# A change to a kernel

A Trainium2 kernel in Tile. Each change is traced through the code before it is run; then its result is given, and at the end why.

## The inputs

From the reference program:

~~~python
D_MODEL = 1024
BATCH = 1
SEQ = 2048
DEPTH = 2
N_META = 16
BLOCK = 128
META_PAD = BLOCK - N_META
HEAD_DIM = 64
ROPE_THETA = 10000.0
NORM_EPS = 1e-6
NEG_INF = -1e30
SWA_HEADS = D_MODEL // (2 * HEAD_DIM)
SWA_KV_HEADS = SWA_HEADS // 4
SWA_GROUP = SWA_HEADS // SWA_KV_HEADS
SWA_WINDOW = 128
SWA_WIDTH = SWA_HEADS * HEAD_DIM
SWA_KV_WIDTH = SWA_KV_HEADS * HEAD_DIM
CONV_CHANNELS = D_MODEL // 2
CONV_WIDTH = 31
CONV_LN_EPS = 1e-5
SB_HEADS = D_MODEL // HEAD_DIM
SB_WIDTH = SB_HEADS * HEAD_DIM
AB_SPLITS = (SWA_WIDTH, SWA_KV_WIDTH, SWA_KV_WIDTH, SWA_WIDTH, 2 * CONV_CHANNELS, CONV_CHANNELS)
AB_IN = sum(AB_SPLITS)
AB_MIX = SWA_WIDTH + CONV_CHANNELS
SB_SPLITS = (SB_WIDTH, SB_WIDTH, SB_WIDTH, SB_WIDTH)
SB_IN = sum(SB_SPLITS)
N_EVEN = (DEPTH + 1) // 2
N_ODD = DEPTH // 2
kernel_name = "hybrid_swa_conformer_stickbreaking_trunk"
_drawn_inputs = setup_inputs
def setup_inputs(seed: int = 0) -> dict:
    key = jax.random.key(seed)
    ks = jax.random.split(key, 16)
    f32 = jnp.float32
    nrm = lambda k, s: jax.random.normal(k, s, dtype=f32)
    return {
        "x": nrm(ks[0], (BATCH, SEQ, D_MODEL)),
        "meta_tokens": nrm(ks[1], (N_META, D_MODEL)),
        "ab_pre_norm": 1.0 + 0.05 * nrm(ks[2], (N_EVEN, D_MODEL)),
        "ab_w_in": nrm(ks[3], (N_EVEN, D_MODEL, AB_IN)) * D_MODEL ** -0.5,
        "ab_sinks": nrm(ks[4], (N_EVEN, SWA_HEADS)),
        "ab_conv_w": nrm(ks[5], (N_EVEN, CONV_WIDTH, CONV_CHANNELS)) * CONV_WIDTH ** -0.5,
        "ab_conv_b": 0.02 * nrm(ks[6], (N_EVEN, CONV_CHANNELS)),
        "ab_conv_ln_g": 1.0 + 0.05 * nrm(ks[7], (N_EVEN, CONV_CHANNELS)),
        "ab_conv_ln_b": 0.02 * nrm(ks[8], (N_EVEN, CONV_CHANNELS)),
        "ab_w_pw2": nrm(ks[9], (N_EVEN, CONV_CHANNELS, CONV_CHANNELS)) * CONV_CHANNELS ** -0.5,
        "ab_w_out": nrm(ks[10], (N_EVEN, AB_MIX, D_MODEL)) * AB_MIX ** -0.5,
        "ab_post_norm": 1.0 + 0.05 * nrm(ks[11], (N_EVEN, D_MODEL)),
        "sb_pre_norm": 1.0 + 0.05 * nrm(ks[12], (N_ODD, D_MODEL)),
        "sb_w_in": nrm(ks[13], (N_ODD, D_MODEL, SB_IN)) * D_MODEL ** -0.5,
        "sb_w_out": nrm(ks[14], (N_ODD, SB_WIDTH, D_MODEL)) * SB_WIDTH ** -0.5,
        "sb_post_norm": 1.0 + 0.05 * nrm(ks[15], (N_ODD, D_MODEL)),
    }
def setup_inputs(seed=0):
    import zlib
    import numpy as np
    out = dict(_drawn_inputs(seed))
    spreads = {}
    factors = {'ab_sinks': 8.0, 'ab_conv_ln_b': 3.337}
    for name, (base, spread) in spreads.items():
        noise = np.random.default_rng([zlib.crc32(name.encode()), seed]).standard_normal(out[name].shape)
        drawn = base * np.exp(spread * noise) if base else spread * noise
        out[name] = __import__('jax').numpy.asarray(drawn.astype(out[name].dtype))
    for name, factor in factors.items():
        out[name] = (out[name] * factor).astype(out[name].dtype)
    return out
~~~

## The kernel

This version passes the check below. Parts that the changes do not touch are left out, as marked.

~~~python
from contextlib import ExitStack, nullcontext
from itertools import cycle
import numpy as np
import concourse.bass as bass
import concourse.tile as tile
from concourse import mybir
from concourse.masks import make_identity
F32 = mybir.dt.float32
F32R = mybir.dt.float32r
I32 = mybir.dt.int32
AF = mybir.ActivationFunctionType
ALU = mybir.AluOpType
PSUM = bass.MemoryType.PSUM
DRAM = bass.MemoryType.DRAM
P = 128
D = 1024
KB = D // P
SEQ = 2048
NM = 16
T = SEQ + NM
HD = 64
NT = SEQ // P
HALF = 32
CW = 31
NQ = 4
NPR = 8
NB0 = 22
SBH = 16
LAG = 3
NE = 6
PRE0 = 1
PRE1 = 3
HTAGS = (("raw", "wh", "wl", "wh", "wl"), ("raw", "wh", "wl", "wh", "wl"))
HP = 0
LW = 600.0
EB = 3
NEPS = 1e-6
LEPS = 1e-5
NEG = -1e30
MAGIC = 0x5F3759DF
SUBS = [[(0, 272), (272, 384), (656, 384)], [(1040, 512), (1552, 512)]]
def tok0(t):
    return 0 if t == 0 else NM + (t - 1) * P
def toks(t):
    return NM if t == 0 else P
def interleave_min(main, fill):
    interleave(fill, main)
def interleave(main, fill):
    tm = sum(w for w, _ in main) or 1.0
    tf = sum(w for w, _ in fill)
    m = f = 0.0
    fill = list(fill)
    i = 0
    for w, fn in main:
        fn()
        m += w
        while i < len(fill) and f + fill[i][0] * 0.5 <= m / tm * tf:
            f += fill[i][0]
            fill[i][1]()
# ... lines 60 to 62 left out
class Trunk:
    def __init__(self, tc, a):
        self.tc, self.nc, self.a = tc, tc.nc, a
    def rsqrt(self, pool, out, src, scale, eps, n, eng=None):
        nc = self.nc
        e = eng or nc.vector
        m = pool.tile([P, n], F32, tag="rs_m", name="rs_m")
        t = pool.tile([P, n], F32, tag="rs_t", name="rs_t")
        e.tensor_scalar(m, src, scale, eps, ALU.mult, ALU.add)
        nc.vector.tensor_scalar(out.bitcast(I32), m.bitcast(I32), -0.5, float(MAGIC), ALU.mult, ALU.add)
        for _ in range(3):
            e.tensor_tensor(t, out, out, ALU.mult)
            if e is nc.vector:
                e.scalar_tensor_tensor(t, t, -0.5, m, ALU.mult, ALU.mult)
                e.scalar_tensor_tensor(out, t, 1.5, out, ALU.add, ALU.mult)
            else:
                e.tensor_tensor(t, t, m, ALU.mult)
                e.tensor_scalar(t, t, -0.5, 1.5, ALU.mult, ALU.add)
                e.tensor_tensor(out, out, t, ALU.mult)
    def split(self, hi, lo, src):
        self.nc.gpsimd.tensor_scalar(hi, src, 1.0, 0.0, ALU.mult, ALU.add)
        self.nc.vector.tensor_tensor(lo, src, hi, ALU.subtract)
    def mv(self, out, src):
        self.nc.sync.dma_start(out.bitcast(F32), src.bitcast(F32))
    def mm3(self, out, sh, sl, mh, ml, first, last):
        mm = self.nc.tensor.matmul
        mm(out, sh, mh, start=first, stop=False)
        mm(out, sh, ml, start=False, stop=False)
        mm(out, sl, mh, start=False, stop=last)
    def dram(self, name, shape, dt):
        if name not in self.drams:
            self.drams[name] = self.dp.tile(shape, dt, name=name)
        return self.drams[name]
    def bcast(self, pool, src, name):
        t = pool.tile([P, D], F32, name=name)
        self.nc.sync.dma_start(t, src.partition_broadcast(P))
        return t
    def hsrc(self, t):
        return self.a["meta"] if t == 0 else self.a["x"][(t - 1) * P : t * P, :]
    def pool(self, stack, name, bufs, **k):
        return stack.enter_context(self.tc.tile_pool(name=name, bufs=bufs, reuse_waits="tile", **k))
    def consts(self, ctx):
        cp = self.pool(ctx, "cp", 1, side="left")
        self.ident = cp.tile([P, P], F32, name="ident")
        make_identity(self.nc, self.ident)
        self.h1 = self.dram("h1", [T, D], F32)
        self.hT1 = self.dram("hT1", [P, KB, T], F32)
        self.pj, self.pz, self.pt, self.pav = (self.pool(ctx, n, b, space=PSUM) for n, b in (("pj", 2), ("pz", 3), ("pt", 2), ("pav", 1)))
    def bank(self, which, name):
        pool = getattr(self, which)
        return pool.tile([P, 512], F32, tag=which, name=name)
    def transpose_to(self, xs, n, hi, lo=None):
        nc = self.nc
        for g in range(2):
            pt = self.bank("pz", "tp").rearrange("p (k q) -> p k q", k=4)
            for k in range(4):
                kk = 4 * g + k
                nc.tensor.transpose(pt[:, k, :n], xs[:n, kk * P : kk * P + P], self.ident[:n, :n])
            nc.scalar.copy(hi[:, 4 * g : 4 * g + 4], pt[:, :, :n])
            if lo is not None:
                nc.vector.tensor_tensor(lo[:, 4 * g : 4 * g + 4], pt[:, :, :n], hi[:, 4 * g : 4 * g + 4], ALU.subtract)
    def layer0(self, after=None):
        tc, nc, a = self.tc, self.nc, self.a
        HALO = CW - 1
# ... lines 127 to 134 left out
        wsl = self.dram("wsl", [NB0, P, KB, P], F32R)
        left, right = ExitStack(), ExitStack()
        c0, w2, w3 = (self.pool(left, n, b, side="left") for n, b in (("c0", 1), ("w2", 2), ("w3", 3)))
        masks = []
        for i, n in ((0, NM), (1, NM + P), (2, NM + 2 * P)):
            m = c0.tile([P, n], F32, name=f"mask{i}")
            masks.append(m)
        cv = c0.tile([P, 3, 4], F32, name="cv")
        nsink = c0.tile([P, 8], F32, name="nsink")
        zv = c0.tile([P, 4, P], F32, name="zv")
        pwd = [self.dram(f"pw{i}d", [2, P, KB, P], F32R) for i in "hl"]
        pww = self.pool(left, "pww", 2, side="left")
        big = self.pool(right, "hT", 2, side="right")
        early = right.enter_context(ExitStack())
        s1c, s1, s3 = (self.pool(early, n, b, side="right") for n, b in (("s1c", 1), ("s1", 2), ("s3", 3)))
        gpre = self.bcast(s1c, a["pre0"], "gpre")
        cw = s1c.tile([P, 4, CW], F32, name="cw")
        uh = s1c.tile([P, 4, HALO], F32, name="uh")
        def chunk(c):
            t_lo, t_hi = (0, 5) if c == 0 else (1 + 4 * c, 5 + 4 * c)
            tiles = list(range(t_lo, t_hi))
            return tiles, tok0(t_lo), sum(toks(t) for t in tiles)
        hts = {}
        wo = []
        def wout_half():
            wo.append([big.tile([P, KB, 528], F32R, tag=f"hT{i}", name=f"wo{i}").rearrange("p a b -> p (a b)")[:, : 4 * D].rearrange("p (k d) -> p k d", k=4) for i in "hl"])
        def wout_part(pool, tag, k, hi):
            raw = pool.tile([P, D], F32, tag=tag, name="rawo0")
            nc.sync.dma_start(raw, a["w_out0"][:, k])
            h, l = (w[:, k % 4] for w in wo[k // 4])
            hi(h, raw)
            nc.vector.tensor_tensor(l, raw, h, ALU.subtract)
        def prep(c, t, eng=nc.gpsimd):
            tiles, base, TC = chunk(c)
            if c not in hts:
                hts[c] = tuple(big.tile([P, KB, 528], F32R, tag=f"hT{i}", name=f"hT{i}") for i in "hl")
            hTh, hTl = hts[c]
            n, o = toks(t), tok0(t) - base
            ss = s1.tile([P, 1], F32, tag="ss", name="ss")
            rstd = s1.tile([P, 1], F32, tag="rstd", name="rstd")
            xt = s1.tile([P, D], F32, tag="xt", name="xt")
            nc.sync.dma_start(xt[:n], self.hsrc(t))
            xs = s3.tile([P, D], F32, tag="xs", name="xs")
            if n < P:
                nc.vector.memset(ss, 1.0)
            nc.scalar.activation(xs[:n], xt[:n], AF.Square, accum_out=ss[:n])
            self.rsqrt(s1, rstd, ss, 1.0 / D, NEPS, 1, eng)
            nc.vector.scalar_tensor_tensor(xs[:n], xt[:n], rstd[:n], gpre[:n], ALU.mult, ALU.mult)
            self.transpose_to(xs, n, hTh[:, :, o : o + n], hTl[:, :, o : o + n])
        def stage1(c):
            tiles, base, TC = chunk(c)
            subs = [(0, 272), (272, 256)] if c == 0 else [(0, 512)]
            bg = []
            steps = []
            st = {}
            def run_bg(n):
                for _ in range(min(n, len(bg))):
                    bg.pop(0)()
            def start():
                st["ctab"] = ctab = s1c.tile([P, 528], F32, tag="ctab", name="ctab")
                st["stab"] = stab = s1c.tile([P, 528], F32, tag="stab", name="stab")
                nc.sync.dma_start(ctab[:, :TC], a["ctab"][:, base : base + TC])
                nc.sync.dma_start(stab[:, :TC], a["stab"][:, base : base + TC])
                st["h"], st["l"] = hts.pop(c)
            steps.append((0.0, start))
            def proj(m, evac):
                wh = pww.tile([P, KB, P], F32R, tag="wh", name="wh")
                wl = pww.tile([P, KB, P], F32R, tag="wl", name="wl")
                if c == 0:
                    raw = s3.tile([P, KB, P], F32, tag="xs", name="raw")
                    nc.sync.dma_start(raw, a["w_in0"][m])
                    self.split(wh, wl, raw)
                    self.mv(wsh[m], wh)
                    self.mv(wsl[m], wl)
                else:
                    self.mv(wh, wsh[m])
                    self.mv(wl, wsl[m])
                for s0, sn in subs:
                    ps = self.bank("pj", "pj")
                    for k in range(KB):
                        self.mm3(ps[:, :sn], wh[:, k], wl[:, k], st["h"][:, k, s0 : s0 + sn], st["l"][:, k, s0 : s0 + sn], k == 0, k == KB - 1)
                    evac(ps[:, :sn], s0, sn)
            def conv(j, u, y):
                def first():
                    nc.vector.tensor_scalar(y[:, :TC], u[:, :TC], cw[:, j, 0:1], cv[:, 0, j : j + 1], ALU.mult, ALU.add)
                def tap(w):
                    return lambda: nc.vector.scalar_tensor_tensor(y[:, :TC], u[:, w : w + TC], cw[:, j, w : w + 1], y[:, :TC], ALU.mult, ALU.add)
                bg.append(first)
                bg.extend(tap(w) for w in range(1, CW))
                bg.append(lambda: nc.sync.dma_start(yd[j, :, base : base + TC], y[:, :TC]))
            def glu_b(j):
                sg = s1.tile([P, 528], F32, tag="sg", name="sg")
                st["sg"] = sg
                proj(14 + j, lambda ps, s0, sn: nc.scalar.activation(sg[:, s0 : s0 + sn], ps, AF.Sigmoid))
                run_bg(CB)
            def glu_a(j):
                sg = st["sg"]
                u = s1.tile([P, HALO + 528], F32, tag="u", name="u")
                y = s1.tile([P, 528], F32, tag="y", name="y")
                nc.gpsimd.tensor_scalar(u[:, :HALO], uh[:, j], 1.0, 0.0, ALU.mult, ALU.add)
                proj(10 + j, lambda ps, s0, sn: nc.vector.tensor_tensor(u[:, HALO + s0 : HALO + s0 + sn], ps, sg[:, s0 : s0 + sn], ALU.mult))
                nc.gpsimd.tensor_scalar(uh[:, j], u[:, TC : TC + HALO], 1.0, 0.0, ALU.mult, ALU.add)
                conv(j, u, y)
                run_bg(CB)
            def rope(m, dst):
                qr = s1.tile([P, 528], F32, tag="qr", name="qr")
                qs = s1.tile([P, 528], F32, tag="qs", name="qs")
                proj(m, lambda ps, s0, sn: nc.scalar.copy(qr[:, s0 : s0 + sn], ps))
                for b in range(4):
                    nc.sync.dma_start(qs[b * 32 : b * 32 + 32, :TC], qr[(b ^ 1) * 32 : (b ^ 1) * 32 + 32, :TC])
                nc.vector.tensor_tensor(qr[:, :TC], qr[:, :TC], st["ctab"][:, :TC], ALU.mult)
                nc.vector.tensor_tensor(qs[:, :TC], qs[:, :TC], st["stab"][:, :TC], ALU.mult)
                nc.vector.tensor_tensor(qr[:, :TC], qr[:, :TC], qs[:, :TC], ALU.add)
                nc.sync.dma_start(dst, qr[:, :TC])
                run_bg(CB)
            def vproj():
                vr = s1.tile([P, 528], F32, tag="qr", name="vr")
                proj(5, lambda ps, s0, sn: nc.scalar.copy(vr[:, s0 : s0 + sn], ps))
                for t in tiles:
                    n, o = toks(t), tok0(t) - base
                    pt = self.bank("pt", "pt_v")
                    nc.tensor.transpose(pt[:n, :P], vr[:, o : o + n], self.ident)
                    vt = s1.tile([P, P], F32, tag="vt", name="vt")
                    nc.scalar.copy(vt[:n], pt[:n, :P])
                    nc.sync.dma_start(vd[:n, t], vt[:n])
                if c == 0:
                    for r in range(4):
                        for kv in range(2):
                            hh = 2 * r + kv
                            nc.sync.dma_start(zv[hh * NM : hh * NM + NM, r, kv * HD : kv * HD + HD], vd[:NM, 0, kv * HD : kv * HD + HD])
                run_bg(CB)
            def gate(dst, m, j):
                gt = s1.tile([P, 528], F32, tag="qs", name="gt")
                def ev_g(ps, s0, sn):
                    sg = s1.tile([P, 528], F32, tag="sg", name="sg")
                    nc.scalar.activation(sg[:, :sn], ps, AF.Sigmoid)
                    nc.vector.tensor_tensor(gt[:, s0 : s0 + sn], ps, sg[:, :sn], ALU.mult)
                proj(m + j, ev_g)
                nc.sync.dma_start(dst[j, :, base : base + TC], gt[:, :TC])
                run_bg(CB)
            M = lambda fn, *x: steps.append((1.0, lambda: fn(*x)))
            q = lambda r: M(rope, r, qd[r, :, base : base + TC])
            glu = lambda j: (M(glu_b, j), M(glu_a, j))
            glu(0)
            M(rope, 4, kd[:, base : base + TC])
            M(vproj)
            q(0)
            glu(1)
            q(1)
            q(2)
            q(3)
            glu(2)
            for j in range(3):
                M(gate, gad, 6, j)
            glu(3)
            M(gate, gad, 6, 3)
            nxt = chunk(c + 1)[0] if c + 1 < NQ else []
            for j in range(4):
                M(gate, gbd, 18, j)
            for i, t in zip((19, 15, 11, 7), nxt[::-1]):
                steps.insert(i, (0.0, lambda t=t: prep(c + 1, t)))
            if c == NQ - 1:
                steps.insert(7, (0.0, wout_half))
                for k in range(4):
                    steps.insert(9 + 4 * k, (0.0, lambda k=k: wout_part(s3, "xs", k, lambda h, r: nc.gpsimd.tensor_scalar(h, r, 1.0, 0.0, ALU.mult, ALU.add))))
            steps.append((0.0, lambda: run_bg(len(bg))))
            return steps
        def swa(t):
            n, o = toks(t), tok0(t)
            kind = min(t, 2)
            nk = (NM, NM + P, NM + 2 * P)[kind]
            nb = kind
            S = {}
            def scores():
                S["qT"] = qT = w2.tile([P, 4, P], F32, tag="qT", name="qT")
                nc.sync.dma_start(qT[:, :, :n], qd[:, :, o : o + n].rearrange("r p t -> p r t"))
                S["ga"] = ga = w2.tile([P, 4, P], F32, tag="ga", name="ga")
                nc.sync.dma_start(ga[:, :, :n], gad[:, :, o : o + n].rearrange("r p t -> p r t"))
                kT = w2.tile([P, NM + 2 * P], F32, tag="kT", name="kT")
# ... lines 314 to 318 left out
                if nb:
                    S["vt"] = vt = w2.tile([P, 2, P], F32, tag="vt0", name="vt0")
                    nc.sync.dma_start(vt[:, :nb], vd[:, t - nb + 1 : t + 1])
                S["mx"] = mx = w2.tile([P, 8], F32, tag="mx", name="mx")
                S["p"] = p = w2.tile([P, 8, NM + 2 * P], F32, tag="p", name="p")
                for hh in range(8):
                    r, kv = hh // 2, hh % 2
                    ps = self.bank("pz", "s")
                    nc.tensor.matmul(ps[:n, :nk], qT[kv * HD : kv * HD + HD, r, :n], kT[kv * HD : kv * HD + HD, :nk], start=True, stop=True)
                    nc.vector.tensor_tensor_reduce(p[:n, hh, :nk], ps[:n, :nk], masks[kind][:n], 1.0, NEG, ALU.add, ALU.max, mx[:n, hh : hh + 1])
            def soft():
                p, mx = S["p"], S["mx"]
                l = w2.tile([P, 8], F32, tag="l", name="l")
                nm = w2.tile([P, 8], F32, tag="nm", name="nm")
                es = w2.tile([P, 8], F32, tag="es", name="es")
                nc.vector.scalar_tensor_tensor(nm[:n], mx[:n], -0.125, nsink[:n], ALU.mult, ALU.min)
                nc.vector.tensor_tensor(es[:n], nm[:n], nsink[:n], ALU.subtract)
                nc.scalar.activation(es[:n], es[:n], AF.Exp)
                for hh in range(8):
                    nc.scalar.activation(p[:n, hh, :nk], p[:n, hh, :nk], AF.Exp, bias=nm[:n, hh : hh + 1], scale=0.125, accum_out=l[:n, hh : hh + 1])
                nc.vector.tensor_tensor(l[:n], l[:n], es[:n], ALU.add)
                nc.vector.reciprocal(l[:n], l[:n])
                S["pmc"] = pmc = w2.tile([P, 8, NM], F32, tag="pmc", name="pmc")
                for hh in range(8):
                    nc.gpsimd.tensor_scalar(p[:n, hh, :nk], p[:n, hh, :nk], l[:n, hh : hh + 1], None, ALU.mult)
                nc.gpsimd.tensor_scalar(pmc[:n], p[:n, :, :NM], 1.0, 0.0, ALU.mult, ALU.add)
            def values():
                p, pmc = S["p"], S["pmc"]
                pt = self.bank("pt", "pt_m")
                pm = w2.tile([P, P], F32, tag="pm", name="pm")
                nc.tensor.transpose(pt[:, :n], pmc[:n].rearrange("p a b -> p (a b)"), self.ident[:n, :n])
                nc.scalar.copy(pm[:, :n], pt[:, :n])
                av = self.bank("pav", "av")
                for r in range(4):
                    nc.tensor.matmul(av[:, r * n : r * n + n], zv[:, r], pm[:, :n], start=(r == 0), stop=not nb, skip_group_check=True)
                for bi in range(nb):
                    co = NM + bi * P
                    pTs = []
                    for kv in range(2):
# ... lines 358 to 360 left out
                        pT = w2.tile([P, 512], F32, tag="pT", name="pT")
                        nc.scalar.copy(pT, pt)
                        pTs.append(pT)
                    for kv in range(2):
                        nc.tensor.matmul(av[kv * HD : kv * HD + HD], S["vt"][:, bi, kv * HD : kv * HD + HD], pTs[kv], start=False, stop=(bi == nb - 1), skip_group_check=True)
                mt = w2.tile([P, 4, P], F32, tag="mt", name="mt", bufs=1)
# ... lines 367 to 369 left out
        def cbranch(ut):
            b0 = tok0(ut[0])
            N = sum(toks(t) for t in ut)
            S = {}
            def stats():
                yl = w2.tile([P, 4, 272], F32, tag="yl", name="yl", bufs=1)
                nc.sync.dma_start(yl[:, :, :N], yd[:, :, b0 : b0 + N].rearrange("r p t -> p r t"))
                mv = w2.tile([P, 3, 2], F32, tag="mv", name="mv")
                nc.vector.memset(mv, 1.0)
                S["yns"] = yns = []
                for i, t in enumerate(ut):
                    n, o = toks(t), tok0(t) - b0
                    pt = self.bank("pt", "pt_y")
                    for j in range(4):
                        nc.tensor.transpose(pt[:n, j * P : j * P + P], yl[:, j, o : o + n], self.ident)
                    st = w2.tile([P, 6], F32, tag="bst", name="bst")
                    nc.vector.bn_stats(st[:n], pt[:n])
                    nc.vector.bn_aggr(mv[:n, i], st[:n])
                    yn = w3.tile([P, 512], F32, tag="yn", name="yn")
                    nc.scalar.copy(yn[:n], pt[:n])
                    yns.append(yn)
                cr = w2.tile([P, 3], F32, tag="cr", name="cr")
                self.rsqrt(w2, cr, mv[:, :, 1], 1.0, LEPS, 3, nc.gpsimd)
                for i, t in enumerate(ut):
                    n = toks(t)
                    nc.vector.tensor_scalar(yns[i][:n], yns[i][:n], mv[:n, i, 0:1], cr[:n, i : i + 1], ALU.subtract, ALU.mult)
            def act():
                yns = S["yns"]
                S["ch"] = ch = w2.tile([P, 4, 272], F32R, tag="ch", name="ch", bufs=1)
                S["cl"] = cl = w2.tile([P, 4, 272], F32R, tag="cl", name="cl", bufs=1)
                for j in range(4):
                    pt = self.bank("pt", "pt_c")
                    for i, t in enumerate(ut):
                        n, o = toks(t), tok0(t) - b0
                        nc.tensor.transpose(pt[:, o : o + n], yns[i][:n, j * P : j * P + P], self.ident[:n, :n])
                    sg = w2.tile([P, 272], F32, tag="csg", name="csg")
                    tt = w2.tile([P, 272], F32, tag="ctt", name="ctt")
                    nc.scalar.activation(sg[:, :N], pt[:, :N], AF.Sigmoid, bias=cv[:, 2, j : j + 1], scale=cv[:, 1, j : j + 1])
                    nc.scalar.activation(tt[:, :N], pt[:, :N], AF.Identity, bias=cv[:, 2, j : j + 1], scale=cv[:, 1, j : j + 1])
                    nc.vector.tensor_tensor(tt[:, :N], tt[:, :N], sg[:, :N], ALU.mult)
                    nc.scalar.copy(ch[:, j, :N], tt[:, :N])
                    nc.vector.tensor_tensor(cl[:, j, :N], tt[:, :N], ch[:, j, :N], ALU.subtract)
            def pw():
                ch, cl = S["ch"], S["cl"]
                gb = w2.tile([P, 4, 272], F32, tag="gb", name="gb", bufs=1)
                nc.sync.dma_start(gb[:, :, :N], gbd[:, :, b0 : b0 + N].rearrange("r p t -> p r t"))
                for m in range(4):
                    if m % 2 == 0:
                        wh = pww.tile([P, KB, P], F32R, tag="wh", name="pwh")
                        wl = pww.tile([P, KB, P], F32R, tag="wl", name="pwl")
                        self.mv(wh, pwd[0][m // 2])
                        self.mv(wl, pwd[1][m // 2])
                    ps = self.bank("pj", "pw")
                    for k in range(4):
                        kk = 4 * (m % 2) + k
                        self.mm3(ps[:, :N], wh[:, kk], wl[:, kk], ch[:, k, :N], cl[:, k, :N], k == 0, k == 3)
                    tt = w2.tile([P, 272], F32, tag="ctt", name="mc")
                    nc.vector.tensor_tensor(tt[:, :N], ps[:, :N], gb[:, m, :N], ALU.mult)
                    nc.sync.dma_start(md[4 + m, :, b0 : b0 + N], tt[:, :N])
            return stats, act, pw
        pend = []
        def stage2(c, flush=False):
            tiles, _, _ = chunk(c)
            k = len(tiles) - 2
            sw = [swa(t) for t in tiles]
            units = {k - 1: tiles[:k], len(tiles) - 1: tiles[k:]}
            seq = [sw[0][0]]
            marks = {}
            for i in range(len(tiles)):
                seq.append(sw[i][1])
                if i + 1 < len(tiles):
                    seq.append(sw[i + 1][0])
                seq.append(sw[i][2])
                if i in units:
                    marks[len(seq) - 1] = units[i]
            steps = []
            for i, fn in enumerate(seq):
                steps.append((1.0, fn))
                for p in pend:
                    p[0] -= 1
                while pend and pend[0][0] <= 0:
                    steps.append((1.0, pend.pop(0)[1]))
                if i in marks:
                    f = cbranch(marks[i])
                    pend.extend([[1, f[0]], [3, f[1]], [5, f[2]]])
            if flush:
                steps.extend((1.0, p[1]) for p in pend)
                pend.clear()
            return steps
        CB = 6
        for t in chunk(0)[0]:
            prep(0, t, nc.vector)
        s = stage1(0)
        for i, n in ((0, NM), (1, NM + P), (2, NM + 2 * P)):
            nc.sync.dma_start(masks[i], a[f"mask{i}"])
        nc.sync.dma_start(cv, a["cv"])
        nc.sync.dma_start(nsink, a["sinks"].partition_broadcast(P))
        nc.vector.tensor_scalar(nsink, nsink, -1.0, None, ALU.mult)
        nc.gpsimd.memset(zv, 0.0)
        nc.gpsimd.memset(uh, 0.0)
        nc.sync.dma_start(cw, a["cw"])
        for w, f in s:
            f()
        for m in range(2):
            raw = s3.tile([P, KB, P], F32, tag="xs", name="rawp")
            nc.sync.dma_start(raw, a["w_pw2"][m])
            wh = pww.tile([P, KB, P], F32R, tag="wh", name="pwh")
            wl = pww.tile([P, KB, P], F32R, tag="wl", name="pwl")
            self.split(wh, wl, raw)
            self.mv(pwd[0][m], wh)
            self.mv(pwd[1][m], wl)
        for c in range(NQ - 1):
            interleave(stage1(c + 1), stage2(c))
        early.close()
        b1, b2 = self.pool(right, "b1", 1, side="right"), self.pool(right, "b2", 2, side="right")
        gpost = self.bcast(b1, a["post0"], "gpost")
        gpre1 = self.bcast(b1, a["pre1"], "gpre1")
        wout_half()
        for k in range(4, KB):
            wout_part(b2, "bx", k, nc.scalar.copy)
        def outp(t):
            n, o = toks(t), tok0(t)
            S = {}
            def mm(nh):
                if nh == 0:
                    mi = b1.tile([P, KB, P], F32, tag="mi", name="mi")
                    nc.sync.dma_start(mi[:, :, :n], md[:, :, o : o + n].rearrange("k p t -> p k t"))
                    S["mh"] = mh = b2.tile([P, KB, P], F32R, tag="hh", name="mh")
                    S["ml"] = ml = b2.tile([P, KB, P], F32R, tag="hl", name="ml")
                    nc.scalar.copy(mh[:, :, :n], mi[:, :, :n])
                    nc.vector.tensor_tensor(ml[:, :, :n], mi[:, :, :n], mh[:, :, :n], ALU.subtract)
                    S["yt"] = b2.tile([P, D], F32, tag="yt", name="yt")
                mh, ml = S["mh"], S["ml"]
                w = slice(nh * 512, nh * 512 + 512)
                ps = self.bank("pj", "po")
                for k in range(KB):
                    self.mm3(ps[:n], mh[:, k, :n], ml[:, k, :n], wo[k // 4][0][:, k % 4, w], wo[k // 4][1][:, k % 4, w], k == 0, k == KB - 1)
                nc.scalar.copy(S["yt"][:n, w], ps[:n])
            def post():
                yt = S["yt"]
                xt = b2.tile([P, D], F32, tag="bx", name="bx")
                nc.sync.dma_start(xt[:n], self.hsrc(t))
                ss = b2.tile([P, 2], F32, tag="ss", name="ss")
                if n < P:
                    nc.vector.memset(ss, 1.0)
                rstd = b2.tile([P, 2], F32, tag="rstd", name="rstd")
                xs = b2.tile([P, D], F32, tag="xs", name="xs")
                nc.scalar.activation(xs[:n], yt[:n], AF.Square, accum_out=ss[:n, 0:1])
                self.rsqrt(b2, rstd[:, 0:1], ss[:, 0:1], 1.0 / D, NEPS, 1)
                nc.vector.scalar_tensor_tensor(yt[:n], yt[:n], rstd[:n, 0:1], gpost[:n], ALU.mult, ALU.mult)
                nc.vector.tensor_tensor(xt[:n], xt[:n], yt[:n], ALU.add)
                nc.sync.dma_start(self.h1[o : o + n, :], xt[:n])
                nc.scalar.activation(xs[:n], xt[:n], AF.Square, accum_out=ss[:n, 1:2])
                self.rsqrt(b2, rstd[:, 1:2], ss[:, 1:2], 1.0 / D, NEPS, 1)
                nc.vector.scalar_tensor_tensor(xs[:n], xt[:n], rstd[:n, 1:2], gpre1[:n], ALU.mult, ALU.mult)
                S["xs"] = xs
            def fin():
                ho = b1.tile([P, KB, P], F32, tag="ho", name="ho")
                self.transpose_to(S["xs"], n, ho[:, :, :n])
                nc.sync.dma_start(self.hT1[:, :, o : o + n], ho[:, :, :n])
            return mm, post, fin
        steps = []
        ops = [outp(t) for t in range(chunk(NQ - 1)[0][-1] + 1)]
        for t in range(len(ops) + 2):
            if t < len(ops):
                steps.append((1.0, lambda t=t: ops[t][0](0)))
            if t > 1:
                steps.append((0.0, ops[t - 2][2]))
            if t < len(ops):
                steps.append((1.0, lambda t=t: ops[t][0](1)))
            if 0 < t <= len(ops):
                steps.append((0.0, ops[t - 1][1]))
        n_early = 4 * max(0, len(ops) - NE)
        interleave(stage2(NQ - 1, True), steps[:n_early])
        left.close()
        if after:
            interleave(steps[n_early:-3], after(b2, ("hh", "hl")))
            steps[-2][1]()
            for n, i in ((PRE0, -3), (PRE1, -1)):
                for _ in range(n):
                    self.first.pop(0)[1]()
                steps[i][1]()
        else:
            interleave(steps[n_early:], [])
        right.close()
    def layer1_pools(self):
        self.l1 = ExitStack()
        self.hb = self.pool(self.l1, "hT1", 1, side="left")
        self.lw = self.pool(self.l1, "lw", 2, side="left")
    def load_half(self, hf):
        s0 = (0, NM + 8 * P)[hf]
        th = self.hb.tile([P, KB, NM + 8 * P], F32R, tag="th", name="th")
        tl = self.hb.tile([P, KB, NM + 8 * P], F32R, tag="tl", name="tl")
        steps = []
        tags = cycle(HTAGS[hf])
        def piece(c0, cn, k0, k1):
            tag = next(tags)
            raw = self.lw.tile([P, D], F32, tag=tag, name="hraw", bufs=1 if tag == "raw" else 2)
            r = raw[:, : (k1 - k0) * cn].rearrange("p (k c) -> p k c", k=k1 - k0)
            self.nc.sync.dma_start(r, self.hT1[:, k0:k1, c0 : c0 + cn])
            w = slice(c0 - s0, c0 - s0 + cn)
            self.split(th[:, k0:k1, w], tl[:, k0:k1, w], r)
        for c0, cn in SUBS[hf]:
            kn = D // cn
            for k0 in range(0, KB, kn):
                steps.append((1.0, lambda c0=c0, cn=cn, k0=k0, k1=min(KB, k0 + kn): piece(c0, cn, k0, k1)))
        return (th, tl, s0), steps
    def behind(self):
        g = self.gates
        return self.tc.issue_after(g[-1 - LAG]) if len(g) > LAG else nullcontext()
    def ev(self, i, dt=F32):
        pool, tags, n, bufs = self.evs
        return pool.tile([P, n], dt, tag=tags[i], name=f"ev{i}", bufs=bufs)
    def after0(self, pool, tags):
# ... lines 584 to 594 left out
        def proj(p, hf):
            steps = []
            W = {}
            def wload(m):
                raw = lw.tile([P, KB, P], F32, tag="raw", name="raw1", bufs=1)
                nc.sync.dma_start(raw, self.a["w_in1"][m])
                wh = lw.tile([P, KB, P], F32R, tag="wh", name="wh1")
                wl = lw.tile([P, KB, P], F32R, tag="wl", name="wl1")
                self.split(wh, wl, raw)
                return wh, wl
            def unit(m, c0, n, evac):
                def go():
                    th, tl, h0 = H[hf]
                    if m not in W:
                        W[m] = wload(m)
                    wh, wl = W[m]
                    ps = self.bank("pj", "pj1")
                    s = slice(c0 - h0, c0 - h0 + n)
                    with self.behind():
                        for k in range(KB):
                            self.mm3(ps[:, :n], wh[:, k], wl[:, k], th[:, k, s], tl[:, k, s], k == 0, k == KB - 1)
                    with self.tc.high_priority(offset=HP):
                        evac(ps[:, :n], c0, n)
                steps.append((float(n), go))
            def ev_split(dst):
                def ev(ps, c0, n):
                    hi = self.ev(0, F32R)
                    lo = self.ev(1, F32R)
                    nc.scalar.copy(hi[:, :n], ps)
                    nc.vector.tensor_tensor(lo[:, :n], ps, hi[:, :n], ALU.subtract)
                    self.mv(dst[0][p, :, c0 : c0 + n], hi[:, :n])
                    self.mv(dst[1][p, :, c0 : c0 + n], lo[:, :n])
                return ev
            def ev_v(ps, c0, n):
                vr = self.ev(0)
                nc.scalar.copy(vr[:, :n], ps)
                vo = self.ev(1).rearrange("p (a b) -> p a b", b=P)
                t0 = 0 if c0 == 0 else 1 + (c0 - NM) // P
                ts_ = [t for t in range(t0, NT + 1) if tok0(t) < c0 + n]
                for i, t in enumerate(ts_):
                    o, m = tok0(t) - c0, toks(t)
                    pt = self.bank("pt", "ptv1")
                    nc.tensor.transpose(pt[:m, :P], vr[:, o : o + m], self.ident)
                    nc.scalar.copy(vo[:m, i], pt[:m, :P])
                if t0 == 0:
                    nc.sync.dma_start(vd[p, :NM, 0], vo[:NM, 0])
                    nc.sync.dma_start(vd[p, :, 1 : len(ts_)], vo[:, 1 : len(ts_)])
                else:
                    nc.sync.dma_start(vd[p, :, t0 : t0 + len(ts_)], vo[:, : len(ts_)])
            def ev_g(ps, c0, n):
                sg = self.ev(0)
                gt = self.ev(1)
                nc.scalar.activation(sg[:, :n], ps, AF.Sigmoid)
                nc.vector.tensor_tensor(gt[:, :n], ps, sg[:, :n], ALU.mult)
                nc.sync.dma_start(gd[p, :, c0 : c0 + n], gt[:, :n])
            for m, ev in ((8 + p, ev_split(kd)), (p, ev_split(qd)), (16 + p, ev_v), (24 + p, ev_g)):
                for c0, n in SUBS[hf]:
                    unit(m, c0, n, ev)
            return steps
# ... lines 654 to 656 left out
    def layer1(self):
# ... lines 658 to 661 left out
        c1, w2, w3, w4 = (self.pool(self.l1, n, b, side="right") for n, b in (("c1", 1), ("r2", 2), ("r3", 3), ("r4", 4)))
        zvm = [c1.tile([P, 4, P], F32, name=f"zvm{i}") for i in range(2)]
# ... lines 664 to 668 left out
        def attn(p, hf):
            steps = []
            S = {}
            nt = 8 * (hf + 1)
            zv = zvm[p % 2]
            def start():
                S["k"] = ks = []
                n = NM + nt * P
                for h in range(2):
                    kst = w4.tile([P, T], F32R, tag="kst", name="kst")
                    for i in range(2):
                        self.mv(kst[i * HD : i * HD + HD, :n], kd[i][p, h * HD : h * HD + HD, :n])
                    ks.append(kst)
                S["v"] = vt = w2.tile([P, NT, P], F32, tag="vt1", name="vt1")
                nc.sync.dma_start(vt[:, :nt], vd[p, :, 1 : nt + 1])
                for j in range(4):
                    for h in range(2):
                        r = (2 * j + h) * NM
                        nc.sync.dma_start(zv[r : r + NM, j, h * HD : h * HD + HD], vd[p, :NM, 0, h * HD : h * HD + HD])
            def group(g):
                q0 = NM + g * 4 * P
                S["g"] = gt = w2.tile([P, 512], F32, tag="g1", name="g1")
                nc.sync.dma_start(gt, gd[p, :, q0 : q0 + 512])
                S["av"] = self.bank("pav", "av1")
                S["am"] = w2.tile([P, 4, 2, NM], F32, tag="am", name="am")
                S["started"] = [False, False]
# ... lines 695 to 708 left out
            def qload(m):
                q0 = NM + m * 2 * P
                S["q"] = qs = []
                for h in range(2):
                    for i in range(2):
                        qt = w2.tile([P, 256], F32R, tag=f"q{h}{i}", name="qt")
                        for j in range(2):
                            self.mv(qt[j * HD : j * HD + HD], qd[i][p, h * HD : h * HD + HD, q0 : q0 + 256])
                        qs.append(qt)
            def pair_steps(m):
                es = edges(2 * m + 2)
                steps.append((0.0, lambda: qload(m)))
                carry = c1.tile([P, 4], F32, tag="carry", name="carry", bufs=2)
                qc0 = (2 * m % 4) * P
                def chunk(ei):
# ... lines 724 to 730 left out
                    for h in range(2):
                        for x in range(2):
# ... lines 733 to 739 left out
                            om = w3.tile([P, 512], F32, tag="om", name="om")
                            be = w2.tile([P, 512], F32, tag=f"be{h}{x}", name="be")
                            P_ = w3.tile([P, 513], F32, tag="S", name="S")
# ... lines 743 to 757 left out
                    for c in range(0, b1 - b0, 2):
                        cw = min(2, b1 - b0 - c)
                        aTs = []
                        for h in range(2):
# ... lines 762 to 770 left out
                            aT = w4.tile([P, 512], F32, tag="aT", name="aT")
# ... lines 772 to 786 left out
            def finish(g):
                av = S["av"]
                pt = self.bank("pt", "ptm")
                nc.tensor.transpose(pt[:, :P], S["am"].rearrange("p a b c -> p (a b c)"), self.ident)
                amT = w2.tile([P, P], F32, tag="amT", name="amT")
                nc.scalar.copy(amT, pt[:, :P])
                for j in range(4):
                    nc.tensor.matmul(av[:, j * P : j * P + P], zv[:, j], amT, start=False, stop=(j == 3), skip_group_check=True)
                og = c1.tile([P, 512], F32, tag="og", name="og")
                nc.vector.tensor_tensor(og, av, S["g"], ALU.mult)
                nc.sync.dma_start(od[p, :, g * 512 : g * 512 + 512], og)
# ... lines 798 to 804 left out
        O = {}
        def out_load():
            O["h"] = woh = self.hb.tile([P, KB, D], F32R, tag="th", name="woh")
            O["l"] = wol = self.hb.tile([P, KB, D], F32R, tag="tl", name="wol")
            for k in range(KB):
                raw = lw.tile([P, D], F32, tag="raw", name="rawo", bufs=1)
                nc.sync.dma_start(raw, a["w_out1"][:, k])
                self.split(woh[:, k], wol[:, k], raw)
        def outp(t):
            S = {}
            def mm(nh):
                if nh == 0:
                    o = lw.tile([P, NPR, P], F32, tag="raw", name="o1", bufs=1)
                    nc.sync.dma_start(o, od[:, :, t * P : t * P + P].rearrange("a p t -> p a t"))
                    S["h"] = oh = lw.tile([P, NPR, P], F32R, tag="wh", name="oh")
                    S["l"] = ol = lw.tile([P, NPR, P], F32R, tag="wl", name="ol")
                    self.split(oh, ol, o)
                    S["y"] = w4.tile([P, 2, D], F32, tag="kst", name="hy")
# ... lines 823 to 828 left out
            def post():
                ht, yt = S["y"][:, 0], S["y"][:, 1]
                ss = w2.tile([P, 1], F32, tag="ss", name="ss1")
                rstd = w2.tile([P, 1], F32, tag="rstd", name="rstd1")
                xs = w2.tile([P, D], F32, tag="vt1", name="xs1")
                nc.scalar.activation(xs, yt, AF.Square, accum_out=ss)
                self.rsqrt(w2, rstd, ss, 1.0 / D, NEPS, 1)
                nc.vector.scalar_tensor_tensor(yt, yt, rstd, gpost, ALU.mult, ALU.mult)
                nc.vector.tensor_tensor(xs, ht, yt, ALU.add)
                nc.sync.dma_start(a["out"][t * P : t * P + P, :], xs)
            return [(512.0, lambda: mm(0)), (512.0, lambda: mm(1)), (0.0, post)]
        def load1():
            H[1], steps = self.load_half(1)
            return [(LW, f) for _, f in steps]
# ... lines 843 to 863 left out
def _lay(inputs):
# ... lines 865 to 889 left out
    out["ctab"] = c(np.tile(cos, (4, 1)))
    out["stab"] = c(np.tile(np.concatenate([-sin, sin]), (2, 1)))
# ... lines 892 to 898 left out
def trunk(tc, a):
    with ExitStack() as ctx:
        t = Trunk(tc, a)
        t.drams = {}
        t.dp = ctx.enter_context(tc.tile_pool(name="dp", bufs=1, space=DRAM))
        t.consts(ctx)
        t.layer0(t.after0)
        t.layer1()
def kernel(**inputs):
    import concourse.bacc as bacc
    from concourse.bass_utils import run_bass_kernel_spmd
    arrays = _lay(inputs)
    nc = bacc.Bacc("TRN2", target_bir_lowering=False, num_devices=1)
    a = {n: nc.dram_tensor(f"in_{n}", v.shape, mybir.dt.from_np(v.dtype), kind="ExternalInput").ap() for n, v in arrays.items()}
    a["out"] = nc.dram_tensor("out_0", (SEQ, D), F32, kind="ExternalOutput").ap()
    with tile.TileContext(nc, schedule_with_timeline_sim=True) as tc:
        trunk(tc, a)
    r = run_bass_kernel_spmd(nc, [{f"in_{n}": v for n, v in arrays.items()}], core_ids=[0])
    return r.results[0]["out_0"].reshape(1, SEQ, D)
~~~

## The check

Each version is built for the chip and then run in the instruction-level simulator with its race detector on. The run must end, and the outputs must be finite and agree with the reference within bounds. A version can fail by a data race, a semaphore race, a deadlock, NaN or inf, wrong values, a read of memory that it has not written, or a refusal by the build. The simulator fills memory that was never written with NaN and refuses most reads of bytes that still belong to an earlier tile. Tile gives a tile its slot at its first write; tiles of one tag take their slots in the order in which the code first writes them, while other ready work may be reordered; a deadlock over slots is found when the kernel is built.

## Change 1, to the kernel above

~~~diff
--- before.py
+++ after.py
@@ -147,7 +147,7 @@
         big = self.pool(right, "hT", 2, side="right")
         early = right.enter_context(ExitStack())
         s1c, s1, s3 = (self.pool(early, n, b, side="right") for n, b in (("s1c", 1), ("s1", 2), ("s3", 3)))
-        gpre = self.bcast(s1c, a["pre0"], "gpre")
+        gpre = s1c.tile([P, D], F32, name="gpre")
         cw = s1c.tile([P, 4, CW], F32, name="cw")
         uh = s1c.tile([P, 4, HALO], F32, name="uh")
         def chunk(c):
@@ -164,23 +164,33 @@
             h, l = (w[:, k % 4] for w in wo[k // 4])
             hi(h, raw)
             nc.vector.tensor_tensor(l, raw, h, ALU.subtract)
-        def prep(c, t, eng=nc.gpsimd):
+        def prep(c, ts_, eng=nc.gpsimd, xts=None):
             tiles, base, TC = chunk(c)
             if c not in hts:
                 hts[c] = tuple(big.tile([P, KB, 528], F32R, tag=f"hT{i}", name=f"hT{i}") for i in "hl")
             hTh, hTl = hts[c]
-            n, o = toks(t), tok0(t) - base
-            ss = s1.tile([P, 1], F32, tag="ss", name="ss")
-            rstd = s1.tile([P, 1], F32, tag="rstd", name="rstd")
-            xt = s1.tile([P, D], F32, tag="xt", name="xt")
-            nc.sync.dma_start(xt[:n], self.hsrc(t))
-            xs = s3.tile([P, D], F32, tag="xs", name="xs")
-            if n < P:
+            m = len(ts_)
+            ss = s1.tile([P, m], F32, tag=f"ss{m}", name="ss")
+            rstd = s1.tile([P, m], F32, tag=f"rstd{m}", name="rstd")
+            xts = xts or [s1.tile([P, D], F32, tag="xt", name="xt") for _ in ts_]
+            if any(toks(t) < P for t in ts_):
                 nc.vector.memset(ss, 1.0)
-            nc.scalar.activation(xs[:n], xt[:n], AF.Square, accum_out=ss[:n])
-            self.rsqrt(s1, rstd, ss, 1.0 / D, NEPS, 1, eng)
-            nc.vector.scalar_tensor_tensor(xs[:n], xt[:n], rstd[:n], gpre[:n], ALU.mult, ALU.mult)
-            self.transpose_to(xs, n, hTh[:, :, o : o + n], hTl[:, :, o : o + n])
+            for t, xt in zip(ts_, xts):
+                nc.sync.dma_start(xt[: toks(t)], self.hsrc(t))
+            if c == 0 and ts_[0] == 0:
+                nc.sync.dma_start(gpre, a["pre0"].partition_broadcast(P))
+            xss = []
+            for i, (t, xt) in enumerate(zip(ts_, xts)):
+                n = toks(t)
+                xs = s3.tile([P, D], F32, tag="xs", name="xs")
+                nc.scalar.activation(xs[:n], xt[:n], AF.Square, accum_out=ss[:n, i : i + 1])
+                xss.append(xs)
+            self.rsqrt(s1, rstd, ss, 1.0 / D, NEPS, m, eng)
+            for i, (t, xt, xs) in enumerate(zip(ts_, xts, xss)):
+                n, o = toks(t), tok0(t) - base
+                nc.vector.scalar_tensor_tensor(xs[:n], xt[:n], rstd[:n, i : i + 1], gpre[:n], ALU.mult, ALU.mult)
+                self.transpose_to(xs, n, hTh[:, :, o : o + n], hTl[:, :, o : o + n])
+        rtags = cycle(("yl", "gb", "ch", "cl"))
         def stage1(c):
             tiles, base, TC = chunk(c)
             subs = [(0, 272), (272, 256)] if c == 0 else [(0, 512)]
@@ -191,19 +201,23 @@
                 for _ in range(min(n, len(bg))):
                     bg.pop(0)()
             def start():
+                st["h"], st["l"] = hts.pop(c)
+                if c == 0:
+                    nc.sync.dma_start(cw, a["cw"])
+            def tabs():
                 st["ctab"] = ctab = s1c.tile([P, 528], F32, tag="ctab", name="ctab")
                 st["stab"] = stab = s1c.tile([P, 528], F32, tag="stab", name="stab")
                 nc.sync.dma_start(ctab[:, :TC], a["ctab"][:, base : base + TC])
                 nc.sync.dma_start(stab[:, :TC], a["stab"][:, base : base + TC])
-                st["h"], st["l"] = hts.pop(c)
             steps.append((0.0, start))
             def proj(m, evac):
                 wh = pww.tile([P, KB, P], F32R, tag="wh", name="wh")
                 wl = pww.tile([P, KB, P], F32R, tag="wl", name="wl")
                 if c == 0:
-                    raw = s3.tile([P, KB, P], F32, tag="xs", name="raw")
+                    raw = w2.tile([P, KB, P], F32, tag=next(rtags), name="raw", bufs=1)
                     nc.sync.dma_start(raw, a["w_in0"][m])
-                    self.split(wh, wl, raw)
+                    nc.scalar.copy(wh, raw)
+                    nc.gpsimd.tensor_tensor(wl, raw, wh, ALU.subtract)
                     self.mv(wsh[m], wh)
                     self.mv(wsl[m], wl)
                 else:
@@ -276,6 +290,7 @@
             q = lambda r: M(rope, r, qd[r, :, base : base + TC])
             glu = lambda j: (M(glu_b, j), M(glu_a, j))
             glu(0)
+            steps.append((0.0, tabs))
             M(rope, 4, kd[:, base : base + TC])
             M(vproj)
             q(0)
@@ -292,7 +307,7 @@
             for j in range(4):
                 M(gate, gbd, 18, j)
             for i, t in zip((19, 15, 11, 7), nxt[::-1]):
-                steps.insert(i, (0.0, lambda t=t: prep(c + 1, t)))
+                steps.insert(i, (0.0, lambda t=t: prep(c + 1, [t])))
             if c == NQ - 1:
                 steps.insert(7, (0.0, wout_half))
                 for k in range(4):
@@ -457,17 +472,20 @@
                 pend.clear()
             return steps
         CB = 6
-        for t in chunk(0)[0]:
-            prep(0, t, nc.vector)
+        nc.gpsimd.memset(uh, 0.0)
+        xp = [w2.tile([P, 2, D], F32, tag="p", name="xp") for _ in range(2)]
+        xm = s1.tile([P, D], F32, tag="xt", name="xt")
+        prep(0, [0, 1, 2], nc.vector, [xm, xp[0][:, 0], xp[0][:, 1]])
+        prep(0, [3, 4], nc.vector, [xp[1][:, 0], xp[1][:, 1]])
+        def s2_consts():
+            for m, src in zip(masks, ("mask0", "mask1", "mask2")):
+                nc.sync.dma_start(m, a[src])
+            nc.sync.dma_start(cv, a["cv"])
+            nc.sync.dma_start(nsink, a["sinks"].partition_broadcast(P))
+            nc.vector.tensor_scalar(nsink, nsink, -1.0, None, ALU.mult)
+            nc.gpsimd.memset(zv, 0.0)
         s = stage1(0)
-        for i, n in ((0, NM), (1, NM + P), (2, NM + 2 * P)):
-            nc.sync.dma_start(masks[i], a[f"mask{i}"])
-        nc.sync.dma_start(cv, a["cv"])
-        nc.sync.dma_start(nsink, a["sinks"].partition_broadcast(P))
-        nc.vector.tensor_scalar(nsink, nsink, -1.0, None, ALU.mult)
-        nc.gpsimd.memset(zv, 0.0)
-        nc.gpsimd.memset(uh, 0.0)
-        nc.sync.dma_start(cw, a["cw"])
+        s.insert(5, (0.0, s2_consts))
         for w, f in s:
             f()
         for m in range(2):
~~~

### Trace

1. The hunks, in order.
   - Hunk 1: `gpre` becomes a bare `s1c.tile([P, D], ...)`, with no load at that point.
   - Hunk 2: `prep` takes a list of tiles. Its tags are `ss{m}` and `rstd{m}`, with `xt` tiles optionally supplied. It loads `gpre` when `c == 0 and ts_[0] == 0`. `rtags` cycles over `yl`, `gb`, `ch`, `cl`.
   - Hunk 3: `start` keeps the `hts.pop` and, for chunk 0, loads `cw`. The rope tables move to `tabs`. The chunk 0 `raw` moves from s3 `xs` to w2 under an `rtags` tag with `bufs=1`. The split becomes a ScalarE copy and a GpSimd subtract.
   - Hunk 4: `tabs` is appended after `glu(0)`.
   - Hunk 5: the later `prep` calls pass `[t]`.
   - Hunk 6: the memset of `uh` comes first and `xp`, `xm` hold the first x tiles. Masks, `cv`, `nsink` and `zv` are initialised in `s2_consts`, inserted at index 5 of chunk 0's steps.

2. `gpre`: does a read precede its load? The first call is `prep(0, [0, 1, 2], ...)`, which issues `nc.sync.dma_start(gpre, a["pre0"].partition_broadcast(P))` before the `scalar_tensor_tensor` that reads `gpre[:n]`. The broadcast covers all 128 rows, so every later read finds data.

3. Batched statistics. In the first call m = 3 and `ss` is [128, 3]. Tile 0 has 16 rows, so `nc.vector.memset(ss, 1.0)` fills rows 16 to 127 of column 0 before the three `accum_out` writes. `rsqrt` then reads all 128 × 3 values. In the second call m = 2, and tiles 3 and 4 have 128 rows each, so the accumulators write every element. With m = 1 all later tiles are full. The `rs_m` and `rs_t` tags take the largest width, 3.

4. Slots of `xs`. The first call holds three `xs` at once, and s3 has three buffers. The second call's first write waits for a transpose of the first call's `xs`, and that transpose needs nothing from the second call. No cycle arises.

5. The x tiles. `xp` is [P, 2, 1024] fp32, 8192 bytes, under tag `p`, whose usual tile is 8 × 272 × 4 = 8704 bytes. Two slots hold `xp[0]` and `xp[1]`, and each half is loaded before its Square. Only `xm[:16]` is written, and only `xt[:n]` with n = 16 is read. The `p` tiles of `swa` are first written after chunk 0's stage 1, by which time these have their last readers.

6. `raw` in w2. It takes 8 × 128 × 4 = 4096 bytes against 4 × 272 × 4 = 4352 for `yl`, `gb`, `ch` and `cl`, so the slots need not grow. Chunk 0 makes 22 projections, and each `raw` is freed by its copy and subtract. Stage 2's users of those tags come later in code order. `nc.gpsimd.tensor_tensor(wl, raw, wh, ALU.subtract)` has only SBUF operands, so the Trainium skill's bar on GpSimd touching PSUM is not met here.

7. Moved tables and `cw`. `tabs` sits after `glu(0)` and before `M(rope, 4, ...)`, the first reader of `ctab` and `stab`. `cw` is loaded by `start`, step 0. `uh` is cleared before `s` is even built, and `glu_a(0)` reads it afterwards. These three are closed.

8. Where does `s2_consts` land? The head of chunk 0's list before insertion is: 0 `start`, 1 `glu_b(0)`, 2 `glu_a(0)`, 3 `tabs`, 4 rope for k, 5 `vproj`. The `prep` insertions go in at 19, 15, 11 and 7, all beyond index 5. So `s.insert(5, (0.0, s2_consts))` runs after rope k and directly before `vproj`.
   - `zv`: `vproj` writes its blocks at `zv[hh * NM : ...]` after the memset, so the clear does not erase them.
   - Masks and `nsink` are read only by stage 2, which is traced after chunk 0's stage 1.
   - `cv` remains: who reads it before index 5?

9. `cv` by hand. Step 1, `glu_b(0)`, ends in `run_bg(CB)` with `bg` empty, so nothing runs. Step 2, `glu_a(0)`, calls `conv(0, u, y)`, which appends `first`, 30 taps and a store, then calls `run_bg(CB)` with `CB = 6`. `min(6, 32)` is 6, so `first` and taps 1 to 5 are issued there. `first` is `nc.vector.tensor_scalar(y[:, :TC], u[:, :TC], cw[:, j, 0:1], cv[:, 0, j : j + 1], ALU.mult, ALU.add)` with j = 0. It reads `cv[:, 0, 0:1]`, the convolution bias.

10. Does any earlier line write `cv`? It is created by `cv = c0.tile([P, 3, 4], F32, name="cv")`, and its only printed load is `nc.sync.dma_start(cv, a["cv"])`, now inside `s2_consts` at index 5. The left-out lines 127 to 134 stand before that creation, so they cannot write this tile. The old order loaded `cv` before the loop `for w, f in s`, which made step 2 safe. Tile's dependencies follow trace order, so the read at step 2 has no producer and the DMA at step 5 counts as a later writer. Nothing can move the load in front of the read. A slot is given only at the first write, so the read also names a tile that has none yet.

11. The other channel blocks: `glu(1)` comes after index 5, so its `first` reads a loaded `cv`. Only block j = 0 of chunk 0 is hit, and it is hit on every schedule. Were the read let through, the bytes would be NaN fill and `y` for block 0 would carry NaN into `yd`.

12. Weighing: the batching, slot reuse, table move and new split hold on the printed lines. One fault is certain: `first` of `glu_a(0)` reads `cv` three steps before `s2_consts` loads it. The forecast is a read of never-written memory. NaN further on, or a refusal by the build over the unplaced tile, are lesser alternatives.

Verdict before the run: it reads memory that it has not written, or goes out of bounds (chance of passing: 3 in 100).

### Result

The version read memory that it had not written, or went out of bounds.

~~~text
RuntimeError: Attempt to read data for sbuf tensor cv_100 (id: 10) accessed memory that's uninitialized
~~~

## Trying a fix

Steps 9 and 10 of the trace found this fault: cv_100 in the message is the tile cv, read by first in glu_a(0) before s2_consts loads it at index 5. The load must precede step 2; start, which already loads cw for the same instruction, is the natural place.

~~~diff
--- before.py
+++ after.py
@@ -205,4 +205,5 @@
                 if c == 0:
                     nc.sync.dma_start(cw, a["cw"])
+                    nc.sync.dma_start(cv, a["cv"])
             def tabs():
                 st["ctab"] = ctab = s1c.tile([P, 528], F32, tag="ctab", name="ctab")
@@ -481,5 +482,4 @@
             for m, src in zip(masks, ("mask0", "mask1", "mask2")):
                 nc.sync.dma_start(m, a[src])
-            nc.sync.dma_start(cv, a["cv"])
             nc.sync.dma_start(nsink, a["sinks"].partition_broadcast(P))
             nc.vector.tensor_scalar(nsink, nsink, -1.0, None, ALU.mult)
~~~

With the load in start, chunk 0 writes cv in step 0, ahead of the first convolution instruction and every stage 2 reader, and Tile makes those reads wait. The tile keeps its size and pool, so no space is added. The masks, nsink and zv stay deferred and are still written before their readers. What remains is a fault hidden behind this one, perhaps in the borrowed slots of w2 or in the new split; the trace found none. Chance of passing: 88 in 100.

The patched version passed the check.

The run confirms that with `cv` loaded in `start` the order is cured, with no fault hidden behind it in this check; the patched version was not run on a chip. The patch adds no explicit wait. It gives up only the deferral of the `cv` load: the masks, `nsink` and `zv` stay in `s2_consts`. The printed code shows no other constant read ahead of its load.

## Why change 1 failed

The rule that decides the case is that most reads, this one of `cv` included, need a written source traced ahead of them; that the source must be written comes from the check's description and the message, that it must be traced ahead from Tile's dependencies following trace order (step 10). Before the change, the load of `cv` stood ahead of the loop `for w, f in s`, and that protected every reader in chunk 0.

A chip would be harmed too (not run): the code gives the read no producer, so block 0 of chunk 0 would take leftover SBUF bytes as its bias, and the later load does not recompute `y`.

The trace in hindsight. The forecast was right. Steps 8 to 10 decided it, and their counts hold: `vproj` stood at index 5 before the insertion, and `bg` holds 1 + 30 + 1 = 32 entries when `run_bg(CB)` takes 6. The sizes recount too: 4096 bytes for `raw` against 4352, 8192 for `xp` against 8704, and 22 chunk 0 projections. The result settles the doubt in steps 10 and 12 over a tile not yet placed: the build did not refuse, and the simulator reported uninitialized memory. The patched version passed with the batching, the borrowed slots, `tabs` and the new split in place, which agrees with steps 3 to 7, though no run tested any of them alone.

To carry over. When constant loads are deferred into a step list, expand the list to indices and check each constant's first reader, including work that a background queue such as `bg` issues inside an earlier step.
